# A change to a kernel

A Trainium2 kernel in raw Bass. Each change is traced through the code before it is run; then its result is given, and at the end why.

## The inputs

From the reference program:

~~~python
D_MODEL = 1024
BATCH = 1
SEQ = 512
DEPTH = 2
DEC_BATCH = 1
DEC_SEQ = 64
PAST_LEN = 1024
CHUNK = 64
MIX = D_MODEL
A_HEADS = 8
A_KV_HEADS = 2
A_HEAD_DIM = (MIX // 2) // A_HEADS
WINDOW = 128
WINDOW_CHUNKS = WINDOW // CHUNK
ROPE_THETA = 500000.0
ROPE_DIM = A_HEAD_DIM // 4
M_HEADS = 4
M_HEAD_DIM = (MIX // 2) // M_HEADS
D_FF = 4 * D_MODEL
NORM_EPS = 1e-6
NEG = -1e30
A_Q = A_HEADS * A_HEAD_DIM
A_KV = A_KV_HEADS * A_HEAD_DIM
M_W = M_HEADS * M_HEAD_DIM
IN_COLS = A_Q + 2 * A_KV + 4 * M_W + 2 * M_HEADS
kernel_name = 'hymba_mlstm_swa_sink_streaming_step'
_drawn_inputs = setup_inputs
def setup_inputs(seed: int = 0) -> dict:
    key = jax.random.key(seed)
    ks = jax.random.split(key, 20)
    f32 = jnp.float32
    nrm = lambda k, s: jax.random.normal(k, s, dtype=f32)
    gate_b = jnp.concatenate([
        0.1 * nrm(ks[9], (DEPTH, M_HEADS)),
        jnp.linspace(3.0, 6.0, M_HEADS, dtype=f32)[None, :] + 0.1 * nrm(ks[10], (DEPTH, M_HEADS))], axis=-1)
    return {
        'x_prompt': nrm(ks[0], (BATCH, SEQ, D_MODEL)),
        'x_sample': nrm(ks[1], (DEC_BATCH, DEC_SEQ, D_MODEL)),
        'cache_k': nrm(ks[2], (DEPTH, DEC_BATCH, WINDOW, A_KV_HEADS, A_HEAD_DIM)),
        'cache_v': nrm(ks[3], (DEPTH, DEC_BATCH, WINDOW, A_KV_HEADS, A_HEAD_DIM)),
        'state_C': 0.1 * nrm(ks[4], (DEPTH, DEC_BATCH, M_HEADS, M_HEAD_DIM, M_HEAD_DIM)),
        'state_n': 0.1 * nrm(ks[5], (DEPTH, DEC_BATCH, M_HEADS, M_HEAD_DIM)),
        'state_m': 0.5 * nrm(ks[6], (DEPTH, DEC_BATCH, M_HEADS)),
        'norm1_g': 1.0 + 0.02 * nrm(ks[7], (DEPTH, D_MODEL)),
        'w_in': nrm(ks[8], (DEPTH, D_MODEL, IN_COLS)) * D_MODEL ** -0.5,
        'gate_b': gate_b,
        'attn_sink': 0.5 * nrm(ks[11], (DEPTH, A_HEADS)),
        'mnorm_g': 1.0 + 0.02 * nrm(ks[12], (DEPTH, M_W)),
        'w_out': nrm(ks[13], (DEPTH, MIX, D_MODEL)) * MIX ** -0.5,
        'norm2_g': 1.0 + 0.02 * nrm(ks[14], (DEPTH, D_MODEL)),
        'w_up': nrm(ks[15], (DEPTH, D_MODEL, D_FF)) * D_MODEL ** -0.5,
        'w_down': nrm(ks[16], (DEPTH, D_FF, D_MODEL)) * D_FF ** -0.5,
        'final_g': 1.0 + 0.02 * nrm(ks[17], (D_MODEL,)),
    }
def setup_inputs(seed=0):
    import zlib
    import numpy as np
    out = dict(_drawn_inputs(seed))
    spreads = {}
    factors = {'attn_sink': 8.0, 'mnorm_g': 5.29, 'final_g': 8.245, 'norm2_g': 2.972}
    for name, (base, spread) in spreads.items():
        noise = np.random.default_rng([zlib.crc32(name.encode()), seed]).standard_normal(out[name].shape)
        drawn = base * np.exp(spread * noise) if base else spread * noise
        out[name] = __import__('jax').numpy.asarray(drawn.astype(out[name].dtype))
    for name, factor in factors.items():
        out[name] = (out[name] * factor).astype(out[name].dtype)
    return out
~~~

## The kernel

This version passes the check below. Parts that the changes do not touch are left out, as marked.

~~~python
from contextlib import ExitStack
import concourse.bass as bass
from concourse import mybir
F32 = mybir.dt.float32
F32R = mybir.dt.float32r
ALU = mybir.AluOpType
ACT = mybir.ActivationFunctionType
AX = mybir.AxisListType
P = 128
DM = 1024
KT = DM // P
SEQ, DEC = 512, 64
T = SEQ + DEC
HALF = T // 2
DEPTH = 2
L = 64
NC = T // L
SAMPLE = NC - 1
NP = (NC + 1) // 2
WIN = 128
AH, AG, AD = 8, 2, 64
AJ = AH // AG
MH, MD = 4, 128
AQ, AKV, MW = AH * AD, AG * AD, MH * MD
# ... lines 25 to 33 left out
K_SCALE = float(MD) ** -0.5
# ... lines 35 to 65 left out
        c[a + half:a + 2 * half, C_COS:C_COS + T] = np.cos(ang)
        c[a:a + half, C_SIN:C_SIN + T] = -np.sin(ang)
        c[a + half:a + 2 * half, C_SIN:C_SIN + T] = np.sin(ang)
    r = c[:, C_R:]
    for h in range(MH):
        for base in (0, 32, 64, 96):
            r[base + h, R_ROW + h * P:R_ROW + (h + 1) * P] = 1.0
        r[:, R_NEG + h * P:R_NEG + (h + 1) * P] = np.tril(np.full((P, P), -1e30, np.float32), -1)
    r[:, R_ID:R_ID + P] = np.eye(P)
    return c
# ... lines 76 to 82 stand in the diff
    (y_prompt, y_sample, p_k, p_v, p_C, p_n, p_m, s_k, s_v, s_C, s_n, s_m) = outs
    with ExitStack() as ctx:
        def sem(name):
            return ctx.enter_context(nc.semaphore(name))
        base = (nc.sbuf_base + 63) // 64 * 64
        top = [base]
        def place(name, shape, dt=F32, where=None):
            size = 4
            for n in shape[1:]:
                size *= n
            off = top[0] if where is None else where
            if where is None:
                top[0] += (size + 31) // 32 * 32
                assert top[0] <= nc.sbuf_usable_end, (name, top[0] - nc.sbuf_usable_end)
            return nc.alloc_sbuf_tensor_at(name, shape, dt, offset=off)
        x = place("x", [P, KT, T])
        xg = place("xg", [P, KT, T], where=top[0])
        xh = place("xh", [P, KT, T], F32R)
        xl = place("xl", [P, KT, T], F32R)
        hh_off = top[0]
        hid_h = place("hid_h", [P, KT, T], F32R)
        hl_off = top[0]
        hid_l = place("hid_l", [P, KT, T], F32R)
        xl_off = hh_off - KT * T * 4
        rstage = place("rstage", [P, R_COLS], where=hl_off)
        upper = 4 * T * 4
        qT = place("qT", [P, AJ, T], where=hh_off + upper)
        z = place("z", [P, 4 * MH, T])
        th = place("th", [P, 4, 4, HALF], F32R, where=top[0] - 4 * MH * T * 4)
        tl = place("tl", [P, 4, 4, HALF], F32R, where=top[0] - 2 * MH * T * 4)
        tf = place("tf", [P, 4, 4, HALF], where=top[0] - 2 * MH * T * 4)
# ... lines 114 to 119 stand in the diff
        ssum = place("ssum", [P, T])
        tmp_off = top[0]
        tmp = [place(f"tmp{i}", [P, T]) for i in range(3)]
        sqr = tmp[2]
        stage = place("stage", [P, 2, KT * 2 * P])
        top[0] += 128
        w_hi = place("w_hi", [P, 2, KT * P], F32R)
        w_lo = place("w_lo", [P, 2, KT * P], F32R)
        mix = place("mix", [P, 2, T], where=tmp_off)
        t2f = mix[:, :, :].rearrange("p a (b t) -> p (a b) t", b=2)
        io = place("io", [P, 2 * P])
        ident, ones = io[:, 0:P], io[:, P:2 * P]
# ... lines 132 to 135 left out
        last_sq = place("last_sq", [P, T], where=xl_off)
        gains = place("gains", [P, 56])
        snap = place("snap", [P, 4, HALF], where=top[0])
        cst = place("cst", [P, 3, MH, MD + 1])
        g9 = place("g9", [P, 6 * 16])
        gT = place("gT", [P, NP, 3, MH])
# ... lines 142 to 145 left out
        vwin = place("vwin", [P, NC, P])
# ... lines 147 to 150 left out
        prob = place("prob", [P, AJ, 2 * P], where=tmp_off)
        pT2 = place("pT2", [P, AJ * P], where=tmp_off + AJ * 2 * P * 4)
        end = top[0]
        top[0] = arena
        ktok = place("ktok", [P, MH, MD])
        vtok = place("vtok", [P, MH, MD + 1])
        eexp = place("eexp", [P, MH, P])
        sw = place("sw", [P, MH, P], where=kT_off)
        hx = place("hx", [P, MH, MD + 1], where=xl_off)
        hs = place("hs", [P, MH, MD], where=xl_off + T * 4)
        top[0] = max(top[0], end)
        cout = place("cout", [P, 2, MH * MD], where=arena)
        s21 = place("s21", [P, 2, 4, P], where=arena)
        s34 = place("s34", [P, 4, 2 * P], where=arena + 2 * 4 * P * 4)
        xn = [place("xn_a", [P, 4, T], where=hh_off), place("xn_b", [P, 4, T], where=hl_off)]
# ... lines 166 to 175 left out
        three = lambda bank, r: psum[0:r, bank, 0:3 * (MD + 1)].rearrange("p (h d) -> p h d", h=3)
# ... lines 177 to 179 left out
        psum = ctx.enter_context(nc.psum_tensor("psum", [P, 8, 512], F32))
        acc = [psum[:, 2 * i:2 * i + 2, 0:HALF] for i in range(2)]
        two = lambda ap: ap.rearrange("p (a t) -> p a t", a=2)
        s_const = sem("s_const")
# ... lines 184 to 205 left out
        s_ev, s_od, s_dm = sem("s_ev"), sem("s_od"), sem("s_dm")
        s_sq, s_sa = sem("s_sq"), sem("s_sa")
        s_dve, s_act, s_pool = sem("s_dve"), sem("s_act"), sem("s_pool")
        s_rot = sem("s_rot")
        s_tab = sem("s_tab")
        s_gf, s_g1, s_g2, s_g3, s_g4 = sem("s_gf"), sem("s_g1"), sem("s_g2"), sem("s_g3"), sem("s_g4")
        s_moz, s_moe = sem("s_moz"), sem("s_moe")
        s_cl = sem("s_cl")
        s_set, s_seta, s_setd = sem("s_set"), sem("s_seta"), sem("s_setd")
        s_gt, s_gtd = sem("s_gt"), sem("s_gtd")
# ... lines 216 to 222 stand in the diff
        s_hs, s_back = sem("s_hs"), sem("s_back")
# ... lines 224 to 229 stand in the diff
        s_lhalf, s_lx, s_xgh = sem("s_lhalf"), sem("s_lx"), sem("s_xgh")
        s_xg, s_yt, s_yed, s_yea = sem("s_xg"), sem("s_yt"), sem("s_yed"), sem("s_yea")
        s_kvo, s_mo, s_cno, s_yo = sem("s_kvo"), sem("s_mo"), sem("s_cno"), sem("s_yo")
        def tile_of(s):
            return s if s < S_WOA else (S_WOA + 2 * (s - S_WOA) if s < S_MLP else s + 8)
        def end_tile(g):
            return TILES * (g // SLOTS) + tile_of(g % SLOTS + 1)
        landed, got = {}, [0, 0]
        for n in range(PAIRS * DEPTH):
            got[n % 2] += 16 * {2: 4, 3: 4, 12: 2, 13: 2}.get(n % PAIRS, 1)
# ... lines 240 to 249 left out
        plan_fills("a", 8 * S_MK + S_FILL, 8 * S_WOA, NC, [A_FILL] * NC)
        fills["p", 0, 0] = (8 * S_WOA, 8 * S_WOA + P_FILL[0])
        fills["p", 0, 1] = (8 * S_WOA + P_FILL[0], 8 * S_WOA + sum(P_FILL))
        plan_fills("m", 8 * S_WOA + sum(P_FILL), 8 * S_WOM, NP, M_FILL)
# ... lines 254 to 259 left out
        def gate_pieces(c, i):
            done = []
            for cc in range(NC):
# ... lines 263 to 277 left out
        def n_pt1(l, c):
            return (NC - 1) * l + max(c - 1, 0)
        def n_pt2(l, c):
            return (NC - 1) * l + (c if c < 2 else c - 1)
        def rows(p):
            return L if p == NP - 1 else P
        def pair_cols(p):
            return slice(p * P, p * P + rows(p))
# ... lines 286 to 300 left out
        def _(sp):
            sp.dma_start(io[:], const[:, C_ID:C_ID + 2 * P]).then_inc(s_const, 16)
# ... lines 303 to 373 left out
        def _(pool):
# ... lines 375 to 389 left out
                        last = nc.gpsimd.tensor_tensor(ssum[:], ssum[:], sqr[:], ALU.add)
                        if k < tiles - 1:
                            link(last)
                last.then_inc(s_sum, 1)
            nc.gpsimd.memset(z[:, 13, :], 0.0).then_inc(s_zclear, 1)
            def exponent_rows(l, p):
                a, r = NP * l + p, rows(p)
                if a >= 2:
                    pool.wait_ge(s_e, a - 1)
                nc.gpsimd.tensor_tensor(bd[:, a % 2, :, 0:r],
                                        ncr[:, pair_cols(p)].bitcast(F32).rearrange("p (o t) -> p o t", o=1).to_broadcast([P, MH, r]),
                                        rconst[:, R_ROW:R_ROW + MH * P].bitcast(F32).rearrange(
# ... lines 402 to 407 stand in the diff
                    pool.wait_ge(s_own, NP * l + p + 1)
                    exponent_rows(l, p + 1)
                squares(2 * l + 2)
        @block.scalar
        def _(act):
            chain = [0]
            def link(ins):
                chain[0] += 1
                ins.then_inc(s_act, 1)
                act.wait_ge(s_act, chain[0])
            A = nc.scalar.activation
            zf = z[:, :, :].rearrange("p a t -> p (a t)")
            def split(g):
# ... lines 421 to 427 left out
                if s == 0:
                    act.wait_ge(s_gz, 2)
                    A(w_hi[:, g % 2, :].rearrange("p (k a b) -> p k a b", k=KT, b=32)[:, :, 0:2, 0:MH],
                      gate_raw(n), ACT.Copy).then_inc(s_hi, 1)
                    return
                k = KT if s < S_WOA or s >= S_MLP else 4
                A(w_hi[:, g % 2, :].rearrange("p (k c) -> p k c", k=k),
                  stage[:, n % 2, :].rearrange("p (k q c) -> p k q c", k=k, q=2)[:, :, (s + 1) % 2, :],
                  ACT.Copy).then_inc(s_hi, 1)
            def norm_tile(n, k):
                act.wait_ge(*x_ready(n, k))
                A(xh[:, k, :], x[:, k, :], ACT.Copy, scale=gain(n, k)).then_inc(s_xh, 1)
            def whole_tile(n, k):
                A(xn[k // 4][:, k % 4, :], x[:, k, :], ACT.Copy, scale=gain(n, k)).then_inc(s_xn, 1)
            def round_sums(l, n, b, lo=0, hi=4):
                act.wait_ge(s_tf, 7 * l + n)
                if b == 1:
                    A(th[:, b, lo:hi, :], t2f[:, lo:hi, :], ACT.Copy, scale=-1.0).then_inc(s_th, 1)
                else:
                    A(th[:, b, lo:hi, :], tf[:, b, lo:hi, :], ACT.Copy).then_inc(s_th, 1)
            def rms_of(n):
                act.wait_ge(s_ss, n + 1)
                link(A(two(rms[:]), psum[:, 4:6, 0:HALF], ACT.Ln, bias=eps_col, scale=1.0 / DM))
                link(A(rms[:], rms[:], ACT.Exp, scale=-0.5))
                A(tmp[1][:], rms[:], ACT.Square, scale=0.5 ** 0.5)
                A(two(tmp[0][:]), psum[:, 4:6, 0:HALF], ACT.Identity, bias=eps_col, scale=1.0 / DM).then_inc(s_r0, 1)
# ... lines 454 to 466 left out
            def copy_x(k):
                act.wait_ge(s_xT, 2 + k)
                A(x[:, k, 0:SEQ], psum[:, k, :], ACT.Copy).then_inc(s_x0a, 1)
# ... lines 470 to 487 left out
            A(rconst[:], rstage[:], ACT.Copy).then_inc(s_rcon, 1)
            for l in range(DEPTH):
# ... lines 490 to 507 left out
                link(A(row(2, 1), row(2, 1), ACT.Exp, scale=-1.0))
# ... lines 509 to 515 left out
                act.wait_ge(s_set, l + 1)
                A(vwin[:, 0:4, :], psum[:, 4, :].rearrange("p (n c) -> p n c", n=4), ACT.Copy)
                A(vwin[:, 4:8, :], psum[:, 6, :].rearrange("p (n c) -> p n c", n=4), ACT.Copy).then_inc(s_seta, 1)
# ... lines 519 to 524 left out
                def fill(kind, c, i):
                    for s in slots_done(kind, c, i):
                        split(g0 + s + 2)
                        if S_MO <= s < S_MV:
                            act.wait_ge(s_evac, TILES * l + s + 1)
                            A(z[:, 12 + s - S_MO, :], z[:, 12 + s - S_MO, :], ACT.Exp, scale=-1.0).then_inc(s_moe, 1)
                fill("s", 0, 0)
                for c in range(NC):
                    a, nk = NC * l + c, keys(c)
# ... lines 534 to 536 left out
                    for j in range(AJ):
                        A(prob[:, j, 0:nk], psum[:, 4 + j // 2, (j % 2) * (WIN + L):(j % 2) * (WIN + L) + nk], ACT.Exp,
                          bias=att_s[:, 4 + j:5 + j], scale=A_SCALE, accum_out=att_s[:, 8 + j:9 + j])
                    act.wait_ge(s_sn, a + 1)
                    A(att_s[:, 16:16 + AJ], att_s[:, 12:12 + AJ], ACT.Exp).then_inc(s_p, 1)
                    if c == 3:
                        act.wait_ge(s_g2, l + 1)
                        A(row(5, 1), row(5, 1), ACT.Exp)
                        A(row(5, 2), row(5, 2), ACT.Exp, scale=-2.0)
                        A(row(5), row(5), ACT.Exp)
                        A(g9[0:MH, 32:32 + NP], g9[0:MH, 32:32 + NP], ACT.Exp).then_inc(s_g3, 1)
                    if c == 4:
                        act.wait_ge(s_g4, l + 1)
                        with nc.allow_non_contiguous_dma(reason="four values"):
# ... lines 551 to 554 left out
                    if nk > L:
                        A(pT1[:], psum[:, 6, :], ACT.Copy).then_inc(s_pt1, 1)
                    fill("a", c, 1)
                    act.wait_ge(s_pv, a + 1)
                    A(hid_h[:, 0:AJ, c * L:(c + 1) * L], psum[:, 6, 0:AJ * L].rearrange("p (j q) -> p j q", j=AJ),
                      ACT.Copy).then_inc(s_aoh, 1)
                    fill("a", c, 2)
                ch = lambda b, p: psum[:, b, 0:MH * rows(p)].rearrange("p (h t) -> p h t", h=MH)
                tt = lambda buf, p: buf[:, 0:MH * rows(p)].rearrange("p (h t) -> p h t", h=MH)
                def scores_exp(p):
                    r = rows(p)
                    act.wait_ge(s_e, NP * l + p + 1)
                    A(eexp[0:r, :, 0:r], ch(5, p)[0:r], ACT.Exp).then_inc(s_ex, 1)
# ... lines 568 to 580 stand in the diff
                    act.wait_ge(s_own, NP * l + p + 1)
                    act.wait_ge(s_hs, NP * l + p)
                    A(hx[0:r, 0:3], three(6, r), ACT.Copy).then_inc(s_ownc, 1)
                def head_squares(p):
                    r = rows(p)
                    for h in range(MH):
                        act.wait_ge(s_hx, MH * (NP * l + p) + h + 1)
                        ins = A(hs[0:r, h, :], hx[0:r, h, 0:MD], ACT.Square, accum_out=h_sum[0:r, h:h + 1])
                    ins.then_inc(s_sqh, 1)
                def head_factor(p):
                    r = rows(p)
                    act.wait_ge(s_s2, NP * l + p + 1)
                    link(A(h_rs[0:r], h_m2[0:r], ACT.Ln))
                    link(A(h_rs[0:r], h_rs[0:r], ACT.Exp, scale=-0.5))
                    A(h_sq[0:r], h_rs[0:r], ACT.Square, scale=0.5 ** 0.5).then_inc(s_rs, 1)
                def finish(p):
                    act.wait_ge(s_hm, NP * l + p + 1)
                    A(hid_h[:, MH:2 * MH, pair_cols(p)], tt(tmp[2], p), ACT.Copy).then_inc(s_hmh, 1)
                act.wait_ge(s_kvo, 16 * 6 * (l + 1))
                scores_exp(0)
                weighted_keys(0)
                fill("a", NC, 0)
                fill("p", 0, 0)
                values(0)
                fill("p", 0, 1)
                for p in range(NP):
                    if p:
# ... lines 608 to 616 stand in the diff
                    head_factor(p)
# ... lines 618 to 624 stand in the diff
                for w, (co, no) in enumerate(((p_C, p_n), (s_C, s_n))):
                    act.dma_start(co[l, 0].rearrange("h v k -> v h k"),
                                  cout[:, w, :].rearrange("p (h k) -> p h k", h=MH)).then_inc(s_cno, 16)
                    act.dma_start(no[l, 0], kout[0:MH, w, :]).then_inc(s_cno, 16)
                slot_m, tile_m = g0 + S_MLP, TILES * l + S_MLP + 8
                bank_c = 2 * ((tile_m + 1) % 2)
                def up_hi_raw(g, pi):
                    act.wait_ge(*up_loaded(l, g, pi))
                    A(w_tile(w_hi, slot_m), raw_of(pi)[:, :, 0:P], ACT.Copy).then_inc(s_uh, 1)
                def up_hi_s21(u, n=3):
                    act.wait_ge(s_su, 4 * u + n)
                    A(w_tile(w_hi, slot_m + 1), s21[:].rearrange("p a k c -> p (a k) c"), ACT.Copy).then_inc(s_uh, 1)
                def up_hi_s34(u):
                    act.wait_ge(s_su, 4 * u + 4)
                    A(xh[:, 0:4, HALF:HALF + 2 * P], s34[:], ACT.Copy).then_inc(s_uh, 1)
                def up_hi_a22(pi):
                    A(w6_h[:], raw_of(pi)[:, 4:8, P:2 * P], ACT.Copy).then_inc(s_uh, 1)
                def down_hi(g, i):
                    act.wait_ge(*down_loaded(l, g, i))
                    A(w_tile(w_hi, slot_m + i), tile_raw(i), ACT.Copy).then_inc(s_hi, 1)
                def even_tile(u, pi):
# ... lines 646 to 650 left out
                    A(hid_h[:, 2 * pi, :], mix[:, 0, :], ACT.Copy).then_inc(s_hidh, 1)
                def odd_tile(u, pi):
                    act.wait_ge(s_c22, u + 2)
                    act.wait_ge(s_pr, 7 * u + 7)
                    A(mix[:, 1, 0:HALF], psum[:, 6 + pi % 2, 0:HALF], ACT.Relu, scale=-1.0).then_inc(s_fa, 1)
                    A(mix[:, 1, HALF:T], mix[:, 1, HALF:T], ACT.Relu, scale=-1.0).then_inc(s_od, 1)
# ... lines 657 to 660 left out
                    A(hid_h[:, 2 * pi + 1, :], mix[:, 1, :], ACT.Copy).then_inc(s_hidh, 1)
                def plain_hi(i):
                    act.wait_ge(*up_loaded(l, 0, 0))
                    A(w_tile(w_hi, slot_m + i), tile_raw(i), ACT.Copy).then_inc(s_uh, 2)
                def plain_relu(i, free):
                    A(two(mix[:, i, :]), acc[(tile_m + i) % 2], ACT.Relu).then_inc(free, 1)
                def plain_rest(i, free, step):
# ... lines 668 to 671 left out
                    A(hid_h[:, i, :], mix[:, i, :], ACT.Copy).then_inc(s_hidh, 1)
                def first_pair():
# ... lines 674 to 686 left out
                    A(small[:, 5:6], eps_col, ACT.Copy).then_inc(s_snap, 4)
# ... lines 688 to 693 left out
                def group(g, first=False, last=False):
                    if first:
                        first_pair()
                    for pi in range(int(first), 4):
# ... lines 698 to 701 left out
                        A(snap[:, 0, :], bank_a, ACT.Copy).then_inc(s_snap, 1)
# ... lines 703 to 715 left out
                        A(snap[:, 1, :], bank_a, ACT.Copy).then_inc(s_snap, 1)
                        act.wait_ge(s_pr, 7 * u + 4)
                        act.wait_ge(s_c22, u + 1)
                        A(snap[:, 2, :], psum[:, bank_c + pi % 2, 0:HALF], ACT.Copy).then_inc(s_snap, 1)
# ... lines 720 to 729 left out
                        A(snap[:, 3, :], bank_a, ACT.Copy).then_inc(s_snap, 1)
# ... lines 731 to 743 left out
                    for i in range(KT - 1 if last and l == DEPTH - 1 else KT):
# ... lines 745 to 756 left out
                        elif last:
                            act.wait_ge(*x_ready(2 * DEPTH, i))
                            A(xg[:, i, :], x[:, i, :], ACT.Copy, scale=gain(2 * DEPTH, i)).then_inc(s_xg, 1)
# ... lines 760 to 786 left out
            def last_gained(half):
                cols = slice(half * HALF, (half + 1) * HALF)
                A(xg[:, KT - 1, cols], x[:, KT - 1, cols], ACT.Copy, scale=gain(2 * DEPTH, KT - 1)).then_inc(s_xgh, 1)
            def last_factor(half):
                lo, hi = ((0, 2), (2, 5))[half]
                part = lambda at: att_s[:, at + lo:at + hi]
                act.wait_ge(s_ss, 2 * DEPTH + 1 + half)
                sums = psum[:, 1, lo:hi]
                link(A(part(0), sums, ACT.Ln, bias=eps_col, scale=1.0 / DM))
                link(A(part(0), part(0), ACT.Exp, scale=-0.5))
                A(part(5), part(0), ACT.Square, scale=0.5 ** 0.5)
                A(part(10), sums, ACT.Identity, bias=eps_col, scale=1.0 / DM).then_inc(s_r0, 1)
            def last_columns(t, n, bank):
                m = P if t < 4 else DEC
                act.wait_ge(s_yt, n)
                A(zf[0:m, t * DM + 512:(t + 1) * DM], psum[0:m, bank, :], ACT.Copy,
                  scale=att_s[0:m, t:t + 1]).then_inc(s_yea, 1)
# ... lines 804 to 822 left out
        def _(dve):
# ... lines 824 to 918 left out
            for l in range(DEPTH):
                g0, t0 = SLOTS * l, TILES * l
                def plain(s, out, scale=None):
                    t = t0 + tile_of(s)
                    dve.wait_ge(s_tile, t + 1)
                    if scale is None:
                        return V.tensor_tensor(two(out), acc[t % 2], two(rms[:]), ALU.mult).then_inc(s_evac, 1)
                    return V.scalar_tensor_tensor(two(out), acc[t % 2], scale, two(rms[:]), ALU.mult, ALU.mult).then_inc(s_evac, 1)
# ... lines 927 to 1009 left out
                def gates_parts():
# ... lines 1011 to 1013 left out
                    V.tensor_tensor(g9[0:MH, 48:48 + MH * NP].rearrange("p (c h) -> p c h", c=NP),
                                    g9[0:MH, 32:32 + NP].rearrange("p (c o) -> p c o", o=1).to_broadcast([MH, NP, MH]),
                                    ident[0:MH, 0:MH].rearrange("p (o h) -> p o h", o=1).to_broadcast([MH, NP, MH]),
# ... lines 1017 to 1019 left out
                dve.wait_ge(s_set, l + 1)
                V.tensor_copy(cst[:, 2, :, 0:MD], psum[:, 5, :].rearrange("p (h v) -> p h v", h=MH))
# ... lines 1022 to 1024 left out
                V.tensor_copy(cst[:, 2, :, MD], gains[:, 48 + MH * l:52 + MH * l])
# ... lines 1026 to 1035 left out
                def fill(kind, c, i, early=True, late=True):
                    for s, m, whole in tiles_done(kind, c, i):
                        if not early:
                            pass
                        elif s < S_WOA:
                            tile = s - S_MK + (4 if S_MO <= s < S_MV else -4 if s >= S_MV else 0)
                            plain(s, z[:, tile, :], K_SCALE if s < S_MQ else None)
                        else:
                            add_x(t0 + tile_of(s) + m, 2 * (s - S_WOA) + m)
                        if whole and late:
                            split(g0 + s + 2)
                fill("s", 0, 0)
                for c in range(NC):
                    a, nk = NC * l + c, keys(c)
# ... lines 1050 to 1079 left out
                    cs = slice(c * L, (c + 1) * L)
                    V.tensor_tensor(hid_l[:, 0:AJ, cs], psum[:, 6, 0:AJ * L].rearrange("p (j q) -> p j q", j=AJ),
                                    f(hid_h[:, 0:AJ, cs]), ALU.subtract).then_inc(s_ao, 1)
                    if c == 4:
                        dve.wait_ge(s_gt, l + 1)
                        for q in range(3):
                            V.tensor_copy(gT[:, 0:NP - 1, q, :], psum[:, 7, 0:(NP - 1) * R_BLOCK].rearrange(
                                "p (n c) -> p n c", n=NP - 1)[:, :, 32 * q:32 * q + MH])
                            V.tensor_copy(gT[0:L, NP - 1, q, :],
                                          psum[0:L, 7, (NP - 1) * R_BLOCK + 32 * q:(NP - 1) * R_BLOCK + 32 * q + MH])
                        V.tensor_copy(gD[:], psum[:, 7, 384:384 + NP * MH]).then_inc(s_gtd, 1)
                    fill("a", c, 2)
                    gate_of(c, 2)
                ch = lambda b, p: psum[:, b, 0:MH * rows(p)].rearrange("p (h t) -> p h t", h=MH)
                tt = lambda buf, p: buf[:, 0:MH * rows(p)].rearrange("p (h t) -> p h t", h=MH)
                def weighted(p):
                    r = rows(p)
                    dve.wait_ge(s_swp, NP * l + p + 1)
# ... lines 1098 to 1104 stand in the diff
                        dve.wait_ge(s_own, NP * l + p + 1)
                        dve.wait_ge(s_u, NP * l + p + 1)
                        if l or p:
                            dve.wait_ge(s_hs, NP * l + p)
                            dve.wait_ge(s_st, NP * l + p)
                        V.tensor_copy(hx[0:r, 3], psum[0:r, 5, 0:MD + 1])
                    for h in (3,) if part == 0 else range(3):
                        new = psum[:, 4, h * (MD + 1):(h + 1) * (MD + 1)] if h < 3 else psum[:, 5, 2 * (MD + 1):3 * (MD + 1)]
                        if p == 0:
                            ins = V.tensor_copy(cst[:, 0, h], new)
# ... lines 1115 to 1119 left out
                def heads(p):
                    r = rows(p)
                    if p == 0:
                        dve.wait_ge(s_own, NP * l + 1)
                        V.tensor_copy(hx[0:r, 0:3], three(6, r)).then_inc(s_hx, MH)
                    else:
                        dve.wait_ge(s_ownc, (NP - 1) * l + p)
                        dve.wait_ge(s_old, (NP - 1) * l + p)
                        for h in range(MH):
                            old = (psum[0:r, 7, h * (MD + 1):(h + 1) * (MD + 1)] if h < 3
                                   else psum[0:r, 5, MD + 1:2 * (MD + 1)])
                            V.scalar_tensor_tensor(hx[0:r, h], old, gT[0:r, p, 1, h:h + 1], hx[0:r, h], ALU.mult,
                                                   ALU.add).then_inc(s_hx, 1)
                def head_sums(p):
                    r = rows(p)
                    dve.wait_ge(s_hx, MH * (NP * l + p + 1))
                    den = hx[0:r, :, MD]
                    link(V.scalar_tensor_tensor(h_den[0:r], den, EPS, den, ALU.mult, ALU.mult))
                    link(V.tensor_tensor(h_den[0:r], h_den[0:r], gT[0:r, p, 2, :], ALU.max))
                    dve.wait_ge(s_sqh, NP * l + p + 1)
                    V.scalar_tensor_tensor(h_m2[0:r], h_sum[0:r], 1.0 / MD, h_den[0:r], ALU.mult, ALU.add).then_inc(s_s2, 1)
                def scaled(p):
# ... lines 1142 to 1146 left out
                    V.tensor_tensor(hs[0:r], hx[0:r, :, 0:MD],
                                    h_rs[0:r].rearrange("p (h o) -> p h o", o=1).to_broadcast([r, MH, MD]),
                                    ALU.mult).then_inc(s_hs, 1)
                def gated(p):
                    dve.wait_ge(s_back, NP * l + p + 1)
                    V.tensor_tensor(tt(tmp[2], p), ch(7, p), z[:, 12:16, pair_cols(p)], ALU.mult).then_inc(s_hm, 1)
                def low_part(p):
                    dve.wait_ge(s_hmh, NP * l + p + 1)
                    V.tensor_tensor(hid_l[:, MH:2 * MH, pair_cols(p)], tt(tmp[2], p), f(hid_h[:, MH:2 * MH, pair_cols(p)]),
                                    ALU.subtract).then_inc(s_hmd, 1)
                weighted(0)
                gate_of(NC, 0)
                fill("a", NC, 0)
                fill("p", 0, 0)
                fill("p", 0, 1)
                for p in range(NP):
# ... lines 1163 to 1168 left out
                        low_part(p - 1)
                    else:
                        gate_of(NC, 1)
                    head_sums(p)
                    fill("m", p, 0, late=False)
                    fill("m", p, 1, late=False)
                    if p < NP - 1:
                        weighted(p + 1)
                    scaled(p)
                    if p < NP - 1:
# ... lines 1179 to 1189 stand in the diff
                    dve.wait_ge(s_ct, 2 * (l + 1))
                    V.tensor_copy(cout[:, w, :], psum[:, 6 - w, :])
                    V.tensor_copy(kout[0:MH, w, :], psum[0:MH, 4, w * P:(w + 1) * P]).then_inc(s_co, 1)
                    if w == 0:
                        low_part(NP - 1)
                fill("m", NP, 0, early=False)
                tile_m, slot_m = t0 + S_MLP + 8, g0 + S_MLP
                hid0 = 8 * GROUPS * l
                bank_d, bank_c = 2 * (tile_m % 2), 2 * ((tile_m + 1) % 2)
                def up_lo_raw(u, pi, n=1):
# ... lines 1200 to 1396 left out
            def last_factor(half):
                lo, hi = ((0, 2), (2, 5))[half]
                part = lambda at: att_s[:, at + lo:at + hi]
# ... lines 1400 to 1419 left out
        def _(pe):
            M = nc.tensor.matmul
            TR = nc.tensor.transpose
            zf = z[:, :, :].rearrange("p a t -> p (a t)")
            def products(t, lhs, k, first, last, hi_mov, lo_mov):
                ins = None
                for n, (w, mov) in enumerate(((w_hi, hi_mov), (w_hi, lo_mov), (w_lo, hi_mov))):
                    for a in range(2):
                        ins = M(acc[t % 2][:, a, :], lhs(w), mov[:, k, a * HALF:(a + 1) * HALF],
                                start=first and n == 0, stop=last and n == 2)
                return ins
            def sum_squares(n):
# ... lines 1432 to 1435 left out
                for a in range(2):
                    ins = M(psum[:, 4 + a, 0:HALF], ones, ssum[:, a * HALF:(a + 1) * HALF], start=True, stop=True)
                ins.then_inc(s_ss, 1)
            def unit(l, u):
                s, e = u // 8, u % 8
                g = SLOTS * l + s
                if e == 0:
                    pe.wait_ge(s_lo, g + 1)
                    if s == S_WOA:
                        pe.wait_ge(s_ao, NC * (l + 1))
# ... lines 1446 to 1463 left out
            def wom_first(l):
                g, t = SLOTS * l + S_WOM, TILES * l + tile_of(S_WOM)
                pe.wait_ge(s_lo, g + 1)
                for a in range(2):
                    pe.wait_ge(s_hmd, NP * (l + 1) if a else NP * l + -(-HALF // P))
                    for m in range(2):
                        if a == 0:
                            pe.wait_ge(s_evac, t - 1 + m)
                        for k in range(4):
                            lhs = lambda w: w[:, g % 2, k * 2 * P + m * P:k * 2 * P + (m + 1) * P]
                            for n, (w, mov) in enumerate(((w_hi, hid_h), (w_hi, hid_l), (w_lo, hid_h))):
                                ins = M(acc[(t + m) % 2][:, a, :], lhs(w), mov[:, 4 + k, a * HALF:(a + 1) * HALF],
# ... lines 1476 to 1478 left out
            def fill(l, kind, c, i):
                for u in range(*fills[kind, c, i]):
                    unit(l, u)
            pe.wait_ge(s_const, 16)
            pe.wait_ge(s_xsin, 16)
            for k in range(KT):
                ins = TR(psum[:, 7, k * DEC:(k + 1) * DEC], zf[0:DEC, 4 * DM + k * P:4 * DM + (k + 1) * P], ident[0:DEC, 0:DEC])
            ins.then_inc(s_xT, 1)
            def turn_gains():
                pe.wait_ge(s_par, 6 * 16)
                sraw = zf[0:1, 5 * DM + P:5 * DM + P + DEPTH * AH].rearrange("o (n b) -> o b n", b=2)
                for b in range(2):
                    M(psum[b * L:(b + 1) * L, 6, 56:64], ones[0:1, 0:L], sraw[:, b, :], start=True, stop=True)
                TR(psum[:, 6, 0:56], zf[0:56, 5 * DM:5 * DM + P], ident[0:56, 0:56]).then_inc(s_gnT, 1)
            def turn_x(half):
                def column(k, tiles):
                    for t in tiles:
                        ins = TR(psum[:, k, t * P:(t + 1) * P], zf[:, t * DM + k * P:t * DM + (k + 1) * P], ident)
# ... lines 1497 to 1508 left out
            for l in range(DEPTH):
# ... lines 1510 to 1526 left out
                for n in range(8):
                    TR(psum[:, 4 + n // 4 * 2, (n % 4) * P:(n % 4 + 1) * P], vT[:, n * L:n * L + P], ident)
                for h in range(MH):
                    TR(psum[:, 5, h * P:(h + 1) * P], pT1[:, h * P:(h + 1) * P], ident)
                TR(psum[0:L, 7, 0:P], vT[:, SEQ:T], ident)
                TR(psum[:, 7, P:2 * P], kT[:, SEQ - WIN:SEQ], ident)
                TR(psum[0:DEC, 7, 2 * P:3 * P], kT[:, SEQ:T], ident)
                TR(psum[:, 7, 3 * P:4 * P], kraw[:], ident).then_inc(s_set, 1)
# ... lines 1535 to 1538 left out
                for c in range(NC):
                    a, nk = NC * l + c, keys(c)
                    for j in range(AJ):
                        for g in range(AG):
                            d, at = slice(g * AD, (g + 1) * AD), (j // 2) * (WIN + L)
                            out = psum[(j % 2) * L:(j % 2 + 1) * L, 4 + g, at:at + nk]
                            q = qT[d, j, c * L:(c + 1) * L]
                            if c == SAMPLE:
                                M(out[:, 0:WIN], q, kcT[d, :], start=True, stop=True)
                                ins = M(out[:, WIN:nk], q, kT[d, SEQ:T], start=True, stop=True)
                            else:
                                ins = M(out, q, kT[d, (c + 1) * L - nk:(c + 1) * L], start=True, stop=True)
# ... lines 1551 to 1555 left out
                    if a:
                        pe.wait_ge(s_ao, a)
# ... lines 1558 to 1564 left out
                    for j in range(AJ):
                        if old:
                            ins = TR(psum[:, 6, j * P:(j + 1) * P], prob[:, j, 0:P], ident)
                        if nk == L:
                            ins = TR(psum[:, 7, j * P:(j + 1) * P], prob[:, j, 0:P], ident)
                        elif nk != WIN and j < 2:
                            ins = TR(psum[:, 7, j * P:(j + 1) * P], prob[:, j, WIN:WIN + P], ident)
                    ins.then_inc(s_T, 1)
                    fill(l, "a", c, 1)
                    if old:
                        pe.wait_ge(s_pt1, n_pt1(l, c) + 1)
                        older = vcache[:] if c == SAMPLE else vwin[:, max(c - 2, 0), :]
                        for g in range(AG):
                            ins = M(o4[g * AD:(g + 1) * AD], older[:, g * AD:(g + 1) * AD], of_group(pT1, g), start=True, stop=nk == WIN)
                    if nk > WIN:
                        pe.wait_ge(s_pt2, n_pt2(l, c) + 1)
                        for g, rest in ((0, vwin[0:L, c, 0:AD]), (1, vwin[L:P, c - 1, AD:2 * AD])):
                            ins = M(o4[g * AD:(g + 1) * AD], rest,
                                    pT2[g * L:(g + 1) * L, 0:AJ * L].rearrange("p (j q) -> p j q", j=AJ), start=False, stop=True)
                    elif nk < WIN:
                        pe.wait_ge(s_pt2, n_pt2(l, c) + 1)
                        for g in range(AG):
                            ins = M(o4[g * AD:(g + 1) * AD], vwin[:, c, g * AD:(g + 1) * AD], of_group(pT2, g), start=not old, stop=True)
                    ins.then_inc(s_pv, 1)
                    if c == 4:
                        pe.wait_ge(s_g4, l + 1)
                        pe.wait_ge(s_zclear, 1)
                        for p in range(NP):
                            r = L if p == NP - 1 else P
                            TR(psum[0:r, 7, p * R_BLOCK:(p + 1) * R_BLOCK], z[0:R_BLOCK, 13, p * P:p * P + r],
                               ident[0:R_BLOCK, 0:R_BLOCK])
                        M(psum[:, 7, 384:384 + NP * MH], ones[0:MH, :], g9[0:MH, 48:48 + NP * MH], start=True, stop=True).then_inc(s_gt, 1)
                    fill(l, "a", c, 2)
                head = lambda p, h: slice(h * rows(p), (h + 1) * rows(p))
                wide = lambda at, p: rconst[:, at:at + MH * P].rearrange("p (h t) -> p h t", h=MH)[:, :, 0:rows(p)]
                def scores(p):
# ... lines 1601 to 1608 stand in the diff
                    e5 = psum[:, 5, 0:MH * r].rearrange("p (h t) -> p h t", h=MH)
                    if p:
                        pe.wait_ge(s_hx, MH * a)
# ... lines 1612 to 1622 stand in the diff
                    pe.wait_ge(s_sw, a + 1)
                    pe.wait_ge(s_vev, a + 1)
                    for h in range(MH):
                        ins = M(part(r, 6, h) if h < 3 else part(r, 5, 0), sw[0:r, h, 0:r], vtok[0:r, h], start=True, stop=True)
                    ins.then_inc(s_own, 1)
                def state_parts(p):
                    a, r = NP * l + p, rows(p)
                    pe.wait_ge(s_kev, a + 1)
                    for h in range(MH):
                        ins = M(part(P, 4, h) if h < 3 else part(P, 5, 2), ktok[0:r, h], vtok[0:r, h], start=True, stop=True)
                    ins.then_inc(s_u, 1)
                def from_state(p):
                    a, r = NP * l + p, rows(p)
                    pe.wait_ge(s_hm, a)
                    pe.wait_ge(s_st, a)
                    for h in range(MH):
                        ins = M(part(r, 7, h) if h < 3 else part(r, 5, 1), z[:, 4 + h, pair_cols(p)], cst[:, old_state(p), h],
                                start=True, stop=True)
                    ins.then_inc(s_old, 1)
                def back(p):
                    r = rows(p)
                    pe.wait_ge(s_hs, NP * l + p + 1)
                    for h in range(MH):
                        ins = TR(psum[:, 7, head(p, h)], hs[0:r, h], ident[0:r, 0:r])
# ... lines 1647 to 1662 stand in the diff
                    state_parts(p)
                    if p:
                        back(p - 1)
# ... lines 1666 to 1682 stand in the diff
                for w in range(2):
                    for h in range(MH):
                        TR(psum[:, 6 - w, h * P:(h + 1) * P], cst[:, 1 - w, h, 0:MD], ident)
                    TR(psum[0:MH, 4, w * P:(w + 1) * P], cst[:, 1 - w, :, MD], ident).then_inc(s_ct, 1)
                back(NP - 1)
                wom_first(l)
                for u in range(8 * S_WOM + 8, 8 * S_MLP):
                    unit(l, u)
                tile_m, slot_m, hid0 = TILES * l + S_MLP + 8, SLOTS * l + S_MLP, 8 * GROUPS * l
                bank_d, bank_c = 2 * (tile_m % 2), 2 * ((tile_m + 1) % 2)
                def up_pair(g, pi, first=False, swapped=False):
# ... lines 1694 to 1701 left out
                    def product(bank, weights, moving, start):
                        for k in range(4):
                            (hi, lo), (mh, ml) = weights(k), moving(k)
                            out = psum[:, bank, 0:HALF]
                            M(out, hi, mh, start=start and k == 0, stop=False, skip_group_check=not start)
                            M(out, hi, ml, start=False, stop=False, skip_group_check=not start)
                            ins = M(out, lo, mh, start=False, stop=k == 3, skip_group_check=not start)
# ... lines 1709 to 1785 left out
            def turn(t, half, bank):
                m = P if t < 4 else DEC
                for k in range(4):
                    ins = TR(psum[0:m, bank, k * P:(k + 1) * P], xg[:, half * 4 + k, t * P:t * P + m], ident)
                ins.then_inc(s_yt, 1)
            def column_sum(squares, t, first, last):
                if t < 4:
                    return M(psum[:, 1, t:t + 1], squares[:, t * P:(t + 1) * P], ones[:, 0:1], start=first, stop=last,
                             skip_group_check=True)
                for q in range(2):
                    ins = M(psum[q * DEC:(q + 1) * DEC, 1, 4:5], squares[:, SEQ:T], ones[:, 0:1], start=False, stop=last,
                            skip_group_check=True)
                return ins
            def last_tile():
# ... lines 1800 to 1802 left out
                for a in range(2):
                    cols = slice(a * HALF, (a + 1) * HALF)
                    for k in range(KT):
# ... lines 1806 to 1814 left out
                        for n, (w, mov) in enumerate(((w_hi, hid_h), (w_hi, hid_l), (w_lo, hid_h))):
                            ins = M(acc[1][:, a, :], w[:, (SLOTS * (DEPTH - 1) + S_MLP + 7) % 2, k * P:(k + 1) * P], mov[:, k, cols],
# ... lines 1817 to 1844 left out
_OUTS = [(1, SEQ, DM), (1, DEC, DM)] + [(DEPTH, 1, WIN, AG, AD)] * 2 + [
    (DEPTH, 1, MH, MD, MD), (DEPTH, 1, MH, MD), (DEPTH, 1, MH)] + [(DEPTH, 1, DEC, AG, AD)] * 2 + [
    (DEPTH, 1, MH, MD, MD), (DEPTH, 1, MH, MD), (DEPTH, 1, MH)]
# ... lines 1848 to 1854 left out
    ins = [nc.dram_tensor(name, a.shape, F32, kind="ExternalInput").ap() for name, a in arrays.items()]
# ... lines 1856 to 1859 left out
~~~

## The check

Each version is built for the chip and then run in the instruction-level simulator with its race detector on. The run must end, and the outputs must be finite and agree with the reference within bounds. A version can fail by a data race, a semaphore race, a deadlock, NaN or inf, wrong values, a read of memory that it has not written, or a refusal by the build. The simulator fills memory that was never written with NaN and refuses most reads of bytes that still belong to an earlier tile.

## Change 1, to the kernel above

~~~diff
--- before.py
+++ after.py
@@ -76,7 +76,7 @@
 S_FILL = 6
 A_FILL = (9, 3, 1)
 P_FILL = (2, 2)
-M_FILL = ((2, 1, 1, 1), (2, 2, 1, 1), (2, 2, 1, 1), (2, 2, 1, 1), (2, 1, 0, 0))
+M_FILL = ((1, 1, 3), (2, 1, 3), (2, 1, 3), (2, 1, 3), (2, 1, 0))
 def hymba_step(nc, inputs, outs):
     (x_prompt, x_sample, cache_k, cache_v, state_C, state_n, state_m, norm1_g, w_in, gate_b,
      attn_sink, mnorm_g, w_out, norm2_g, w_up, w_down, final_g, const) = inputs
@@ -114,6 +114,9 @@
         kT_off = top[0]
         kT = place("kT", [P, T])
         vT = place("vT", [P, T])
+        ident_at = 4 * MH * T + T
+        idc = place("idc", [P, P], where=kT_off + T * 4)
+        zi = place("zi", [P, 2 * ident_at], where=kT_off - 4 * MH * T * 4)
         w6_h = place("w6_h", [P, 4, P], F32R, where=kT_off)
         w6_l = place("w6_l", [P, 4, P], F32R, where=kT_off + 4 * P * 4)
         rms = place("rms", [P, T])
@@ -216,7 +219,7 @@
         s_sc, s_neg, s_sn, s_p, s_pn = sem("s_sc"), sem("s_neg"), sem("s_sn"), sem("s_p"), sem("s_pn")
         s_T, s_pt1, s_pt2, s_pv = sem("s_T"), sem("s_pt1"), sem("s_pt2"), sem("s_pv")
         s_aoh, s_ao = sem("s_aoh"), sem("s_ao")
-        s_tv, s_vev, s_tk, s_kev = sem("s_tv"), sem("s_vev"), sem("s_tk"), sem("s_kev")
+        s_tv, s_vev, s_kev = sem("s_tv"), sem("s_vev"), sem("s_kev")
         s_e, s_ex, s_swp, s_sw = sem("s_e"), sem("s_ex"), sem("s_swp"), sem("s_sw")
         s_ownc = sem("s_ownc")
         s_own, s_old, s_hx, s_sqh = sem("s_own"), sem("s_old"), sem("s_hx"), sem("s_sqh")
@@ -224,6 +227,7 @@
         s_u, s_st = sem("s_u"), sem("s_st")
         s_s2, s_rs, s_hm, s_hmh, s_hmd = sem("s_s2"), sem("s_rs"), sem("s_hm"), sem("s_hmh"), sem("s_hmd")
         s_zclear = sem("s_zclear")
+        s_idc = sem("s_idc")
         s_ncr, s_bd = sem("s_ncr"), sem("s_bd")
         s_ct, s_co = sem("s_ct"), sem("s_co")
         s_lsq = sem("s_lsq")
@@ -402,6 +406,9 @@
                                             "p (h t) -> p h t", h=MH)[:, :, 0:r], ALU.mult).then_inc(s_bd, 1)
             pool.wait_ge(s_rcon, 1)
             for l in range(DEPTH):
+                pool.wait_ge(s_set, l + 1)
+                pool.wait_ge(s_const, 16)
+                nc.gpsimd.tensor_copy(idc[:], ident).then_inc(s_idc, 1)
                 pool.wait_ge(s_ncr, l + 1)
                 exponent_rows(l, 0)
                 for p in range(NP - 1):
@@ -568,13 +575,14 @@
                 def values(p):
                     r = rows(p)
                     act.wait_ge(s_tv, NP * l + p + 1)
-                    A(vtok[0:r, :, 0:MD], psum[0:r, 7, :].rearrange("p (h d) -> p h d", h=MH), ACT.Copy).then_inc(s_vev, 1)
+                    A(vtok[0:r, :, 0:MD], psum[0:r, 6, :].rearrange("p (h d) -> p h d", h=MH), ACT.Copy).then_inc(s_vev, 1)
                 def weighted_keys(p):
                     r = rows(p)
-                    act.wait_ge(s_tk, NP * l + p + 1)
+                    act.wait_ge(s_sw, NP * l + p + 1)
                     act.wait_ge(s_gtd, l + 1)
                     for h in range(MH):
-                        ins = A(ktok[0:r, h], psum[0:r, 7, h * MD:(h + 1) * MD], ACT.Copy, scale=gT[0:r, p, 0, h:h + 1])
+                        keys_out = psum[0:r, (4, 7)[h // 2], h % 2 * 256 + P:h % 2 * 256 + 2 * P]
+                        ins = A(ktok[0:r, h], keys_out, ACT.Copy, scale=gT[0:r, p, 0, h:h + 1])
                     ins.then_inc(s_kev, 1)
                 def own_part(p):
                     r = rows(p)
@@ -608,9 +616,9 @@
                         own_part(p)
                         finish(p - 1)
                     fill("m", p, 0)
-                    head_squares(p)
                     if p < NP - 1:
                         values(p + 1)
+                    head_squares(p)
                     fill("m", p, 1)
                     if p < NP - 1:
                         scores_exp(p + 1)
@@ -618,7 +626,6 @@
                     if p < NP - 1:
                         weighted_keys(p + 1)
                     fill("m", p, 2)
-                    fill("m", p, 3)
                 fill("m", NP, 0)
                 finish(NP - 1)
                 act.wait_ge(s_co, 2 * (l + 1))
@@ -1098,7 +1105,9 @@
                     dve.wait_ge(s_ex, NP * l + p + 1)
                     if p == 0:
                         V.memset(vtok[:, :, MD:MD + 1], 1.0)
-                    V.tensor_tensor(sw[0:r, :, 0:r], ch(4, p)[0:r], eexp[0:r, :, 0:r], ALU.mult).then_inc(s_sw, 1)
+                    pairs = lambda buf: buf[0:r].rearrange("p (k h) t -> p k h t", k=2)[:, :, :, 0:r]
+                    scores = psum[0:r, 4:8:3, :].rearrange("p k (h b t) -> p k h b t", h=2, b=2)[:, :, :, 0, 0:r]
+                    V.tensor_tensor(pairs(sw), scores, pairs(eexp), ALU.mult).then_inc(s_sw, 1)
                 def new_state(p, part):
                     r = rows(p)
                     if part == 0:
@@ -1179,11 +1188,9 @@
                         fill("m", p, 0, early=False)
                         fill("m", p, 1, early=False)
                         fill("m", p, 2)
-                        fill("m", p, 3)
                 fill("m", NP - 1, 0, early=False)
                 fill("m", NP - 1, 1, early=False)
                 fill("m", NP - 1, 2)
-                fill("m", NP - 1, 3)
                 fill("m", NP, 0, late=False)
                 gated(NP - 1)
                 for w in range(2):
@@ -1601,8 +1608,12 @@
                     r, cs = rows(p), pair_cols(p)
                     if p:
                         pe.wait_ge(s_st, NP * l + p)
+                        pe.wait_ge(s_hx, MH * (NP * l + p))
                     for h in range(MH):
-                        ins = M(psum[0:r, 4, head(p, h)], z[:, h, cs], z[:, 4 + h, cs], start=True, stop=True)
+                        at = (4 + h) * T + p * P
+                        query_and_ident = zi[:, at:at + 2 * (ident_at - at)].rearrange("p (b c) -> p b c", b=2)[:, :, 0:P]
+                        out = psum[0:r, (4, 7)[h // 2], h % 2 * 256:(h % 2 + 1) * 256].rearrange("p (b c) -> p b c", b=2)
+                        ins = M(out, z[:, h, cs], query_and_ident, start=True, stop=True)
                     ins.then_inc(s_swp, 1)
                 def exponents(p):
                     a, r = NP * l + p, rows(p)
@@ -1612,11 +1623,11 @@
                     M(e5, rconst[:, R_ID:R_ID + P], wide(R_NEG, p), start=True, stop=False)
                     pe.wait_ge(s_bd, a + 1)
                     M(e5, acl[:, p * P:(p + 1) * P], bd[:, a % 2, :, 0:r], start=False, stop=True).then_inc(s_e, 1)
-                def token_major(p, tile, signal):
+                def values(p):
                     r = rows(p)
                     for h in range(MH):
-                        ins = TR(psum[0:r, 7, h * MD:(h + 1) * MD], z[:, tile + h, pair_cols(p)], ident)
-                    ins.then_inc(signal, 1)
+                        ins = TR(psum[0:r, 6, h * MD:(h + 1) * MD], z[:, 8 + h, pair_cols(p)], ident)
+                    ins.then_inc(s_tv, 1)
                 part = lambda r, bank, n: psum[0:r, bank, n * (MD + 1):(n + 1) * (MD + 1)]
                 def own_keys(p):
                     a, r = NP * l + p, rows(p)
@@ -1647,16 +1658,15 @@
                     ins.then_inc(s_back, 1)
                 pe.wait_ge(s_evac, TILES * l + S_MO)
                 pe.wait_ge(s_rcon, 1)
+                pe.wait_ge(s_idc, l + 1)
                 scores(0)
                 exponents(0)
-                token_major(0, 0, s_tk)
                 fill(l, "a", NC, 0)
                 fill(l, "p", 0, 0)
-                pe.wait_ge(s_kev, NP * l + 1)
+                pe.wait_ge(s_ao, NC * (l + 1))
                 pe.wait_ge(s_evac, TILES * l + S_WOA)
-                token_major(0, 8, s_tv)
+                values(0)
                 fill(l, "p", 0, 1)
-                pe.wait_ge(s_ao, NC * (l + 1))
                 for p in range(NP):
                     a = NP * l + p
                     own_keys(p)
@@ -1666,17 +1676,17 @@
                     fill(l, "m", p, 0)
                     if p:
                         from_state(p)
+                    if p < NP - 1:
+                        if p:
+                            pe.wait_ge(s_ownc, (NP - 1) * l + p)
+                        else:
+                            pe.wait_ge(s_hx, MH * (a + 1))
+                        values(p + 1)
                     fill(l, "m", p, 1)
                     if p < NP - 1:
                         scores(p + 1)
-                        pe.wait_ge(s_hx, MH * (a + 1))
-                        token_major(p + 1, 8, s_tv)
                         exponents(p + 1)
                     fill(l, "m", p, 2)
-                    if p < NP - 1:
-                        pe.wait_ge(s_vev, a + 2)
-                        token_major(p + 1, 0, s_tk)
-                    fill(l, "m", p, 3)
                 fill(l, "m", NP, 0)
                 pe.wait_ge(s_st, NP * (l + 1))
                 pe.wait_ge(s_hx, MH * NP * (l + 1))
~~~

### Trace

1. The diff, in order.
 - `M_FILL` goes from four counts per pair to three.
 - `idc` is placed at `kT_off + T * 4`, and `zi` starts at z's first byte.
 - `s_tk` goes and `s_idc` comes.
 - Pool copies `ident` into `idc` after `s_set`.
 - ACT `values` reads bank 6. `weighted_keys` reads banks 4 and 7 after `s_sw`.
 - ACT `head_squares` moves behind `values(p + 1)`.
 - ACT and DVE lose `fill("m", p, 3)`.
 - DVE `weighted` reads banks 4 and 7 through `psum[0:r, 4:8:3, :]`.
 - PE `scores` multiplies by query and identity together, 256 columns per head. `token_major` becomes `values` into bank 6.
 - The PE loop is reordered, with waits on `s_idc`, `s_ao`, `s_ownc` and `s_hx`.

2. Addresses. z holds 16·576 = 9216 words, or 36864 bytes, a multiple of 32, so kT follows at word 9216. kT is 576 words (2304 bytes), so vT and `idc` begin at word 9792. `ident_at` = 16·576 + 576 = 9792, which matches. `zi` is 19584 words = 78336 bytes. z begins after five 18432-byte buffers (92160 bytes), so `zi` ends near 170.5 KB plus the base, inside the usable SBUF.

3. Moving operand. For p=0, h=0: `at` = 2304, half-length 7488, so block 0 is query tile 4 and block 1 starts at 9792. For p=2, h=1: `at` = 2880+256 = 3136, half 6656, and block 1 is again at 9792. For p=4, h=3: `at` = 4032+512 = 4544, half 5248, same result. The output is two blocks of 128 fp32, 256 columns, inside a 512-column bank. The second block is z[:,h,cs].T times identity, the token-major keys that the transpose used to give.

4. Does the last pair read unwritten words? With r=64, block 0 still takes 128 columns, so it reaches the first 64 columns of the next tile; at h=3 that is tile 8, a value tile. `plain` stores slots from `S_MV` there. PE's `values(0)` has waited for `s_evac` at `TILES * l + S_WOA` long before `scores(4)`, so tile 8 is written. `weighted` reads only 0:r of that block; the extra columns go unused.

5. Who writes `idc`, and what does it destroy? It covers vT columns 0..127. The printed vT reads are the transposes ahead of `s_set`, and Pool waits for `s_set`. PE waits `s_idc >= l+1`. `sw` occupies bytes 0..2047 from `kT_off` and `idc` bytes 2304..2815: disjoint. `w6_l` (2048..4095) does overlap, but belongs to the MLP, behind DVE's `s_swp` waits. In layer 1 the Pool copy waits for the second `s_set`, after layer 0's MLP products. DVE's new vT write follows its wait on the last `s_swp`. Pool touches SBUF only.

6. Banks at the start. Does `scores(0)` hit a bank 7 still being read? The last attention chunk has nk > WIN and PE waits `s_pt2` before its products, so DVE's copy from bank 7 has finished; the gT copies precede it on DVE. `values(0)` needs bank 6 free of the attention output: `s_ao >= NC*(l+1)` now stands before it, and `s_ao` follows DVE's subtraction, which reads what ACT rounded. ACT and DVE are both done with bank 6.

7. Banks 4 and 7 across a trip. `scores(p+1)` waits `s_st` = NP·l+p+1, so new_state(p) has read bank 4, and `s_hx` = 4(NP·l+p+1), so heads(p) has read the old part in bank 7. For p=1, l=0 these are 2 and 8. DVE `weighted` then reads both banks, and ACT waits `s_sw` before reading them, so the two readers never overlap. PE's next writers are state_parts(p+1) into bank 4 and back(p) into bank 7; own_keys has waited `s_sw` and state_parts `s_kev` ahead of both. from_state(p) then waits `s_hm` for gated(p-1). The PSUM page of the Trainium skill says two engines in one bank and quadrant collide even on reads; these waits separate them.

8. Bank 6 across a trip. At p=0, values(1) waits `s_hx` = 4, after DVE's copy from `three(6, r)`. At p=1..3 it waits `s_ownc` = (NP-1)·l+p, after ACT's own_part. DVE reads no bank 6 in those heads. own_keys(p+1) waits `s_vev`, after ACT's copy out. The overwrite of `vtok` follows `s_tv`, behind own_keys(p) and state_parts(p) in PE order; the Trainium skill's tensor page says matmuls complete in program order. ktok's rewrite is similarly behind `s_sw`, which rests on `s_swp`.

9. Does moving `head_squares` close a cycle? At p=0: DVE head_sums(0) needs ACT head_squares(0), behind ACT values(1), behind PE values(1), behind fill m00. That fill is unit 4 alone, whose bank was evacuated by the `S_WOA` wait. heads(0), which PE needs, comes earlier on DVE than head_sums. For p>0 heads already needs from_state, after the same fill, and `s_ownc` comes from own_part, earlier on ACT. ACT `weighted_keys(0)` needs `s_sw`, whose inputs `s_ex` and `s_swp` precede it. No cycle is visible.

10. Fill counts. Sums stay 5, 6, 6, 6, 3 = 26. With P_FILL's 4, two of the 32 units remain for NP. Starts relative to `8 * S_WOA`: m0 4/5/6..9, m1 9/11/12..15, m2 15/17/18..21, m3 21/23/24..27, m4 27/29..30. Tile 3 starts at unit 12 in m1's last fill; its bank's tile 1 ended at unit 8 and DVE stores it in m0's last fill. Tile 5 starts at unit 20 in m2's last fill; tile 3 ended at 16, stored in m2's first fill before `weighted(3)`. Slot 2 starts at 16, its split following slot 0's end in m0. Slot 3 starts at 24, split after slot 1 in m2. All printed calls with index 3 are removed. The body of `plan_fills` is left out.

11. Operands. `4:8:3` gives banks 4 and 7; the view has free sizes 2, 2, r with steps 1536, 256, 1. `pairs(sw)` and `pairs(eexp)` have the same shape and head order: bank 4 heads 0 and 1, bank 7 heads 2 and 3. That is three free dimensions, matching the three 3-D patterns the Trainium skill gives for tensor_tensor, and only one tensor input lies in PSUM. ACT's `keys_out` takes columns 128..255 or 384..511, the identity halves.

12. The riskiest new access is the combined `zi` operand, which reads z and `idc` under another name; the `ident_at` arithmetic, the `S_WOA` wait and `s_idc` close it. The next is bank 7 shared by keys, old part and `back`, closed by `s_hx`, `s_kev` and `s_hm`. No fault was met in the printed lines; the remaining doubt lies in left-out readers of vT and in the fill planner. The forecast is that the version passes.

Verdict before the run: it passes the check (chance of passing: 84 in 100).

### Result

The version read memory that it had not written, or went out of bounds.

~~~text
RuntimeError: Attempt to read data for sbuf tensor zi_64 (id: 21) accessed memory that's potentially conflicting with
  - z_57 (line 97, 
~~~

## Trying a fix

The message refuses a read through `zi` (tensor `zi_64`, id 21) because its bytes potentially conflict with `z` (`z_57`, line 97); the list is cut after that. The change places `zi` over `z`, but nothing ever writes `zi`: DVE's `plain` stores the queries through `z`, Pool stores the identity through `idc`. `scores` then reads words `at..at+127` and `9792..9919` as `zi`. Steps 2 and 3 counted those addresses rightly; ownership is what fails. Waits cannot cure it. Both blocks must be written and read as one tensor. `z` has 9216 words, the identity starts at 9792, and the two-block slice ends at 19584 - `at`, so that tensor needs 19584 words, or 34 tiles. Growing z's own tensor keeps its other readers consistent; storing only the queries through `zi` would break `from_state`. No second printed operand has this slip.

~~~diff
--- before.py
+++ after.py
@@ -108,5 +108,7 @@
         upper = 4 * T * 4
         qT = place("qT", [P, AJ, T], where=hh_off + upper)
-        z = place("z", [P, 4 * MH, T])
+        zw = place("zw", [P, 2 * (4 * MH + 1), T])
+        z = zw[:, 0:4 * MH, :]
+        top[0] -= (4 * MH + 2) * T * 4
         th = place("th", [P, 4, 4, HALF], F32R, where=top[0] - 4 * MH * T * 4)
         tl = place("tl", [P, 4, 4, HALF], F32R, where=top[0] - 2 * MH * T * 4)
@@ -116,6 +118,6 @@
         vT = place("vT", [P, T])
         ident_at = 4 * MH * T + T
-        idc = place("idc", [P, P], where=kT_off + T * 4)
-        zi = place("zi", [P, 2 * ident_at], where=kT_off - 4 * MH * T * 4)
+        zi = zw[:, :, :].rearrange("p a t -> p (a t)")
+        idc = zi[:, ident_at:ident_at + P]
         w6_h = place("w6_h", [P, 4, P], F32R, where=kT_off)
         w6_l = place("w6_l", [P, 4, P], F32R, where=kT_off + 4 * P * 4)
~~~

`z`, `idc` and `zi` become views of `zw`, so query and identity are read under the name that wrote them. Subtracting 18 tiles restores the old `top[0]`, so `th`, `tl`, `kT` and all later offsets stay. Two risks remain: a left-out use of `z` that needs a tensor rather than a view, and an overlap rule judging whole tensors instead of bytes, since `zw` now lies under many later ones. The existing partial overlaps make the second unlikely. A pass is expected. Chance of passing: 77 in 100.

The patched version passed the check.

The run confirms the ownership fault and that `zw` may lie under later placements; it was not run on a chip. `zw` moves no byte and adds no wait: the program does as before and only the check is quiet. The change stays whole, and no other printed place needs mending. "needs 19584 words, or 34 tiles" is false: the smallest `at` is 2304, so the slices end by word 17280, 30 tiles.

## Why change 1 failed

The deciding rule is the check's: most reads are refused when their bytes still belong to another tile, and semaphores do not transfer ownership. Before the change `scores` read `z[:, 4 + h, cs]`, the name its producer used. The addresses were right and the waits on `s_evac` and `s_idc` stood before the product, so the printed code shows no chip harm from the alias.

The trace in hindsight. Step 12 went wrong: it singled out the operand "which reads z and `idc` under another name" and then closed it with "the `ident_at` arithmetic, the `S_WOA` wait and `s_idc`". Those settle address and time, not ownership. Step 4 made the same assumption: tile 8 "is written", but as `z`, never as `zi`. Step 5 asked who writes `idc` and never put the question for `zi`.

The printed code showed the difference. Older overlays are filled under their own names before use, for example `A(th[:, b, lo:hi, :], tf[:, b, lo:hi, :], ACT.Copy)` and `A(w6_h[:], ...)`. `zi` had a `place` line and a read, and no printed write.

The address figures in steps 2 and 3 recount correctly, and the patched version keeps those addresses.

To carry over. When a change reads bytes through an allocation that overlaps others, look for a write of those bytes under that name before the read, with no write to them under another name in between; correct addresses and semaphores do not satisfy a checker that tracks which allocation owns the bytes.
